# A change to a kernel

A Trainium2 kernel in raw Bass. Each change is traced through the code before it is run; then its result is given, and at the end why.

## The inputs

From the reference program:

~~~python
D_MODEL = 1024
BATCH = 1
SEQ = 256
DEPTH = 1
ATTN_HEADS = 8
ATTN_KV_HEADS = 2
ATTN_GROUP = ATTN_HEADS // ATTN_KV_HEADS
ATTN_HEAD_DIM = 64
ATTN_WIDTH = ATTN_HEADS * ATTN_HEAD_DIM
KV_WIDTH = ATTN_KV_HEADS * ATTN_HEAD_DIM
WINDOW = 128
ATTN_BLOCK = 128
HGRN_HEADS = 4
HGRN_DK = 128
HGRN_DV = 128
HGRN_WIDTH = HGRN_HEADS * HGRN_DK
HGRN_V_WIDTH = HGRN_HEADS * HGRN_DV
HGRN_CHUNK = 32
N_BRANCHES = 2
IN_WIDTH = ATTN_WIDTH + 2 * KV_WIDTH + 2 * HGRN_WIDTH + 2 * HGRN_V_WIDTH + N_BRANCHES * D_MODEL
PEER_HEADS = 8
PEER_N_KEYS = 128
PEER_N_EXPERTS = PEER_N_KEYS * PEER_N_KEYS
PEER_KEY_DIM = 128
PEER_TOPK = 16
PEER_TOKEN_BLOCK = 128
EPS = 1e-6
MASK_VALUE = -1e30
N_MEM = 256
D_MIX = D_MODEL
D_A = D_MIX // 4
D_B = D_MIX // 4
D_C = D_MIX // 2
H_A = 4
H_B = 4
H_C = 4
DH_A = D_A // H_A
DH_B = D_B // H_B
DH_C = D_C // H_C
CHUNK = 128
CONV_B = 31
CONV_C = 4
CONV_F = 3
N_XHEADS = 4
DH_X = D_MODEL // N_XHEADS
D_FF = ((8 * D_MODEL // 3 + 255) // 256) * 256
def setup_inputs(seed=0):
    out = dict(first_inputs(seed))
    for name, value in second_inputs(seed + 1).items():
        if name != "x":
            out[name + "_2"] = value
    return out
def setup_inputs(seed=0):
    import zlib
    import numpy as np
    out = dict(_drawn_inputs(seed))
    spreads = {}
    factors = {'hgrn_lb_logits': 3.351,
     'norm_mix_g_2': 2.989,
     'b_igate_2': 64.0,
     'ln_a_g_2': 8.0,
     'ln_a_b_2': 8.0,
     'conv_b_b_2': 4.061,
     'gn_b_g_2': 8.0,
     'gn_b_b_2': 8.0,
     'conv_c_b_2': 3.574,
     'hn_c_g_2': 7.824,
     'skip_c_2': 8.0,
     'norm_x_g_2': 8.0,
     'norm_mem_g_2': 8.0,
     'norm_ffn_g_2': 11.962,
     'conv_f_b_2': 17.227,
     'final_g_2': 7.844}
    for name, (base, spread) in spreads.items():
        noise = np.random.default_rng([zlib.crc32(name.encode()), seed]).standard_normal(out[name].shape)
        drawn = base * np.exp(spread * noise) if base else spread * noise
        out[name] = __import__('jax').numpy.asarray(drawn.astype(out[name].dtype))
    for name, factor in factors.items():
        out[name] = (out[name] * factor).astype(out[name].dtype)
    return out
~~~

## The kernel

This version passes the check below. Parts that the changes do not touch are left out, as marked.

~~~python
from contextlib import ExitStack
import numpy as np
import concourse.bass as bass
from concourse import mybir
ALU = mybir.AluOpType
ACT = mybir.ActivationFunctionType
F32 = mybir.dt.float32
F32R = mybir.dt.float32r
BF16 = mybir.dt.bfloat16
F16 = mybir.dt.float16
U32 = mybir.dt.uint32
I32 = mybir.dt.int32
AX = mybir.AxisListType.X
P = 128
D = 1024
T = 256
TB = 2
KD = D // P
DFF = 2816
EPS = 1e-6
# ... lines 21 to 28 left out
NG = 32
NJ = P // NG
NPK = P // NJ
TD = T - NG
# ... lines 33 to 88 left out
BASE, NU = {}, 0
for _name, _k in STREAMS:
    BASE[_name] = NU
# ... lines 92 to 109 left out
def on_pool(i):
# ... lines 111 to 114 left out
    if slot == BASE["w_xk"] or i in (BASE["w_pq"] + 1, BASE["w_up"] + 1):
        return True
    return BASE["w2_t"] + 6 <= slot < BASE["w2_t"] + 14
def low_table():
    out, n = [], {"lo_dve": 0, "lo_pool": 0}
    for i in range(NU):
        by = "lo_pool" if on_pool(i) else "lo_dve"
        n[by] += 1
        out.append((by, n[by]))
# ... lines 124 to 131 stand in the diff
SCALED0 = {1: 2, 5: 6}
B_TAPS = (2, 0, 0, 3, 6, 7, 7, 6)
U1_STEPS = (1,) * 13 + (2,)
SEMS = """
hi lo_dve lo_pool w acc0 acc1 acc2 ev_act ev_dve
n_sq n_sum n_rstd n_scaled n_scaled0 n_tr n_hi n_lo r_add r_part final half
sig lb_dve lb_act at_bias at_pe at_act at_dve hi_ev hg_pe hg_act hg_dve mg_sum mg_hi mg_lo
sc_pe sc_act rt_pe rt_act rt_dve g_og g_pe g_mul ca_hi ca_lo
wsT wg_hi wg_lo gr_pe gr_act gr_dve ma_pe ma_act ma_dve ma_pool mb_pe mb_act mb_dve mc_pe mc_act mc_dve
# ... lines 141 to 147 stand in the diff
        self.sem, self.n = sem, 0
    def __call__(self, ins):
        self.n += 1
        return ins.then_inc(self.sem, 1)
class Side:
    def __init__(self):
        self.lists, self.marks = [[], [], [], []], set()
    def step(self, n=1):
        for _ in range(n):
            for z in self.lists:
                went = False
                while z and not went:
                    try:
                        next(z[0])
                        went = True
                    except StopIteration:
                        z.pop(0)
# ... lines 165 to 170 left out
def build(nc, x, mem, wdram, keep_d, con0_d, con1_d, con2_d, keys_d, w2c_d, gf_d, gf2_d,
          gffn_d, utab, out):
    ctx = ExitStack()
    with ctx:
        def sb(name, n, dt=F32, c=ctx):
            return c.enter_context(nc.sbuf_tensor(name, [P, n], dt))
        def sem(name):
            return ctx.enter_context(nc.semaphore(name))
        banks = [ctx.enter_context(nc.psum_tensor(f"bank{i}", [P, 512], F32)) for i in range(8)]
        raw = [sb(f"raw{i}", UNIT) for i in range(NRAW)]
        whi = [sb(f"whi{i}", UNIT, F32R) for i in range(NSPL)]
# ... lines 182 to 189 stand in the diff
        with ExitStack() as c:
            wgp = (sb("wgh", 8 * 36, F32R, c), sb("wgl", 8 * 36, F32R, c))
        oh1 = sb("oh1", OB * P, F16)
        og_eq = sb("og_eq", OB * 64, F16)
        og = sb("og", 2 * OB * 64, F16)
        gate2 = sb("gate2", 2 * T, F16)
        row_b = sb("row_b", T, F16)
# ... lines 197 to 203 stand in the diff
        with ExitStack() as c:
            A2 = sb("A2", 32768, c=c)
        with ExitStack() as c:
            R3 = (sb("R3h", 4096, F32R, c), sb("R3l", 4096, F32R, c))
            A3 = sb("A3", 24576, c=c)
        A4 = sb("A4", 8192)
        R4 = (sb("R4h", 5632, F32R), sb("R4l", 5632, F32R))
# ... lines 211 to 217 left out
        def pick(tile, at, table):
# ... lines 219 to 222 left out
        def t3(ap, a):
            return ap.rearrange("p (a b) -> p a b", a=a)
        def t4(ap, a, b):
            return ap.rearrange("p (a b c) -> p a b c", a=a, b=b)
        def two(ap, n):
            return [t3(a, n) for a in ap]
# ... lines 229 to 233 left out
            return A2[:, at:at + n]
        at0 = NCON2 + D + 1536
        def a3(at, n):
            assert at0 + at + n <= 24576, (at, n)
# ... lines 238 to 244 stand in the diff
        q_s = a1(1536, 1024)
        f_s = a1(2560, 1024)
        hg_s = a1(3584, 1024)
        hi_s = a1(4608, 1024)
# ... lines 249 to 304 left out
        acts = t3(A2[:, 0:P * TD], P)
        hrep = a2(31744, 1024)
        pk_acc = hrep
        pk_idx = small[:, 16:16 + NPK].bitcast(U32)
        pk_gate, pk_dot, pk_co, pk_f = (small[:, o:o + NPK] for o in (48, 80, 112, 144))
        def pk_slot(g):
            return g % 3 if g < EARLY else 3 + g % 3
        def pk_buf(g):
# ... lines 313 to 322 stand in the diff
        mT = two(sub(R3, 2048, 4096), 8)
        assert 8192 + at0 + 2048 <= TD * 70 and 8192 + at0 + 4096 <= TD * 79
        C2 = pick(A3, 0, OFF2)
        gfin = A3[:, NCON2:NCON2 + D]
        wc = A3[:, NCON2 + D:NCON2 + D + 1536].rearrange("p (q h e) -> p q h e", q=3, h=4)
# ... lines 328 to 333 stand in the diff
        aT = t3(a3(6656, 512), 2)
        gT = t3(a3(7168, 512), 2)
        xcT = t3(a3(7680, 1024), 4)
        ocT = t3(a3(8704, 1024), 4)
        vg = a3(9728, 512)
        xcv = t3(a3(10240, 1024), 4)
        qTm = t3(a3(11264, 1024), 4)
        kTm = t3(a3(12288, 1024), 4)
        vn1 = a3(13312, 1032).rearrange("p (c h v) -> p c h v", c=2, h=4)
        rows = a3(14848, 2304)
# ... lines 344 to 364 left out
        qT2 = t3(a3(6144, 2048), 8)
        p2 = t4(a3(8192, 2048), 4, 2)
        pT2 = a3(10240, 2048).rearrange("p (a h t) -> p a h t", a=2, h=4)
        oT2 = yT
        sx = small[:, 200:248]
        xs = A4[:, 2048:4096]
        gF = A4[:, 0:1024]
        cF = A4[:, 1024:2048]
        gfin2 = A4[:, 6144:7168]
# ... lines 374 to 380 stand in the diff
            free = [None] * 8
            side, mid = Side(), Side()
            pair = [0]
            def use(b):
                if free[b]:
                    e.wait_ge(*free[b])
                free[b] = None
            def mm(o, l, r, st=True, sp_=True):
                return e.matmul(o, l, r, start=st, stop=sp_, skip_group_check=True)
            def three(o, a, b, start, stop):
                mm(o, a[0], b[0], start, False)
                mm(o, a[0], b[1], False, False)
                return mm(o, a[1], b[0], False, stop)
            def tr(o, i):
                k = i.shape[0]
                return e.transpose(o, i, ident[0:k, 0:k])
            def unit(i):
                by, n = LOW[i]
                e.wait_ge(s[by], n)
                return W(i)
# ... lines 401 to 404 left out
            def norm_pe(j, src, bks=(0, 1, 2, 3), spins=(0, 0)):
                for b in range(TB):
                    if spins[b]:
                        spin(spins[b], 7)
                    for k2 in range(4):
                        if b == 0:
                            use(bks[k2])
                        e.wait_ge(s["n_scaled"], SCALED[j] + 4 * b + k2 + 1)
                        for kk in range(2):
                            ins = tr(banks[bks[k2]][:, (kk * 2 + b) * P:(kk * 2 + b + 1) * P],
                                     src[:, b * D + (2 * k2 + kk) * P:b * D + (2 * k2 + kk + 1) * P])
                        ins.then_inc(s["n_tr"], 1)
                for k2 in range(4):
                    free[bks[k2]] = (s["n_lo"], 8 * j + 2 * k2 + 2)
            def norm_tile(j, src, b, k):
                if k % 2 == 0:
                    if b == 0 and j in SCALED0:
                        e.wait_ge(s["n_scaled0"], SCALED0[j] + k // 2 + 1)
                    else:
                        e.wait_ge(s["n_scaled"], SCALED[j] + (4 * b if j not in SCALED0 else 0) + k // 2 + 1)
                o = (k // 4 * 2 + b) * P
                ins = tr(banks[k % 4][:, o:o + P], src[:, b * D + k * P:b * D + (k + 1) * P])
                if b:
                    ins.then_inc(s["n_tr"], 1)
            def first_head(src, spins):
                def tile(b, k):
                    if k % 2 == 0:
                        if b == 0 and k < 4:
                            e.wait_ge(s["n_scaled0"], k // 2 + 1)
                        else:
                            e.wait_ge(s["n_scaled"], k // 2 - 1 if b == 0 else 3 + k // 2)
                    o = (k // 4 * 2 + b) * P
                    ins = tr(banks[k % 4][:, o:o + P], src[:, b * D + k * P:b * D + (k + 1) * P])
                    if b:
                        ins.then_inc(s["n_tr"], 1)
# ... lines 440 to 448 left out
                wa, wb = (two(W(i), KD) for i in range(2))
                e.wait_ge(s["lo_dve"], 1)
                for k in range(KD):
                    e.wait_ge(s["n_lo"], k + 1)
                    if k < 4:
                        tile(1, k + 4)
                    if k == 4:
                        e.wait_ge(s["hi"], 1)
# ... lines 457 to 472 left out
            def norm_head(j, src, u0, spins):
# ... lines 474 to 480 left out
                bk = 4 + pair[0] % 3
                use(bk)
                spin(spins[2], 7)
                for i in range(2):
                    wv = two(unit(u0 + i), KD)
                    for k in range(KD):
                        if i == 0:
                            e.wait_ge(s["n_lo"], 8 * j + k + 1)
# ... lines 489 to 498 left out
            def normed(j):
                return lambda k: e.wait_ge(s["n_lo"], 8 * j + 2 * (k // 2) + 2) if k % 2 == 0 else None
            def lin_T(u0, units, src, K, first=None, after=None, steps=(1,), c0=0):
                per = KD // K
                for u in range(units):
                    i = u0 + u
                    wv = [z.rearrange("p (n k c) -> p n k c", n=per, k=K) for z in unit(i)]
                    for j in range(per):
                        n = u * per + j
                        q = pair[0]
                        bk = 4 + q % 3
# ... lines 510 to 526 left out
            def lin_A(u0, src, K, N, bks, ready, pair=True, split=None):
# ... lines 528 to 538 left out
                for u in range(units - 2 if pair else units):
                    ready(u * per)
                    wv = [t3(z, per) for z in unit(u0 + u)]
                    block(u, 0, wv)
                    mid.step()
                    block(u, 1, wv).then_inc(s["w"], 1)
# ... lines 545 to 549 left out
                wa = [t3(z, per) for z in unit(u0 + units - 2)]
                wb = [t3(z, per) for z in unit(u0 + units - 1)]
                block(units - 2, 0, wa)
                block(units - 1, 0, wb).then_inc(s["acc0"], 1)
                if nh == 2:
                    block(units - 2, 1, wa, 0)
                    block(units - 1, 1, wb, 0).then_inc(s["acc1"], 1)
                    if split is not None:
                        for c in range(2):
                            if c:
                                e.wait_ge(s["r_add"], 4 * split + 1)
# ... lines 561 to 572 left out
                    else:
                        block(units - 2, 1, wa, 1).then_inc(s["w"], 1)
                        block(units - 1, 1, wb, 1).then_inc(s["w"], 1)
                else:
                    block(units - 2, 1, wa).then_inc(s["w"], 1)
                    block(units - 1, 1, wb).then_inc(s["w"], 1)
# ... lines 579 to 626 left out
            def hgrn_inner(z):
                e.wait_ge(s["hg_dve"], 12)
                bk = (7, 3)[z]
# ... lines 630 to 663 left out
            def hgrn():
# ... lines 665 to 689 left out
                for z in range(2):
                    e.wait_ge(s["hg_act"], 8 + z)
                    use(1 + z)
                    mm(banks[1 + z][:, :], C1("mean128"), h_sq[:, z * 512:(z + 1) * 512]).then_inc(s["hg_pe"], 1)
# ... lines 694 to 705 left out
            def gates(half):
                o1 = t4(oh1[:, :], OP, P)
                o2 = og[:, :].rearrange("p (m j i r) -> p m j i r", m=OP, j=2, r=2)
                for g in range(NGRP):
                    G = NGRP * half + g
                    bk = gate_bank(half, g)
                    yield
                    e.wait_ge(s["g_og"], G + 1)
                    use(bk)
                    for q in range(OB):
                        for j in range(2):
                            ins = mm(banks[bk][:, q * 64:(q + 1) * 64], o1[:, q // 2, :, q % 2], o2[:, q // 2, j, :, q % 2],
                                     j == 0, j == 1)
                    ins.then_inc(s["g_pe"], 1)
                    free[bk] = (s["g_mul"], G + 1)
                    yield
# ... lines 722 to 730 stand in the diff
                yield
                yield
                yield
                norm_pe(3, scr3, spins=(0, 4))
                yield
            def gate_rows():
                e.wait_ge(s["wg_lo"], 1)
                use(0)
# ... lines 739 to 751 left out
                tr(banks[1][:, 16:20], t0[:, P:T]).then_inc(s["gr_pe"], 1)
# ... lines 753 to 770 left out
            def mixer_b():
# ... lines 772 to 777 left out
                mm(banks[7][:, :], C2("mean64"), conv_o).then_inc(s["mb_pe"], 1)
# ... lines 779 to 782 left out
                mm(banks[7][:, :], C2("mean64"), conv_p).then_inc(s["mb_pe"], 1)
# ... lines 784 to 800 left out
            def mixer_c():
# ... lines 802 to 847 left out
                for h in range(4):
# ... lines 849 to 853 left out
                    mm(banks[h][:, 258:387], qTm[:, h, P:T], cn[:, h, :]).then_inc(s["hd_pe"], 1)
# ... lines 855 to 921 left out
            wv = [t3(z, KD) for z in unit(i)]
# ... lines 923 to 925 left out
            wv = [t3(z, KD) for z in unit(i + 1)]
# ... lines 927 to 945 left out
            lin_A(BASE["w_out"], mrg, KD, D, (0, 1, 2, 3), lambda k: e.wait_ge(s["mg_lo"], k // 2 + 1),
# ... lines 947 to 950 left out
            for b in range(TB):
                for g in range(4):
                    e.wait_ge(s["ev_act"], PAIR_FREED[PAIR["w_pq"] + 2 * g + 1][1])
                    use(g)
                    for q in range(4):
                        ins = mm(banks[g][:, q * P:(q + 1) * P], qT[:, 4 * g + q, b * P:(b + 1) * P],
                                 keys[:, (4 * g + q) * P:(4 * g + q + 1) * P])
                    ins.then_inc(s["sc_pe"], 1)
                    free[g] = (s["sc_act"], 4 * b + g + 1)
            side.lists[0] += [routing(0), routing(1)]
            lin_T(BASE["u"], 62, hTv, KD, steps=U1_STEPS, c0=NG)
            side.drain()
# ... lines 963 to 1005 stand in the diff
            e.wait_ge(s_con2, 16)
            side.drain()
            side.lists[2].append(gate_rows())
            lin_T(BASE["w2_t"], 2, hTv, KD, normed(3))
            lin_T(BASE["w2_t"] + 2, 2, hTv, KD)
            side.lists[0].append(mixer_b())
            side.lists[1].append(mixer_c())
            lin_T(BASE["w2_t"] + 4, 8, hTv, KD)
            bv = 4 + pair[0] % 3
            use(bv)
            for i in range(2):
                wv = [t3(z, 4) for z in unit(BASE["w2_v"] + i)]
# ... lines 1018 to 1058 left out
            lin_A(BASE["w_down"], aF, 22, D, (0, 1, 2, 3), lambda k: e.wait_ge(s["ff_lo"], k + 1), split=4)
        def act_program(e):
# ... lines 1061 to 1063 left out
            def act(o, i, func, **kw):
                return e.activation(o, i, func, **kw)
            def hi(i):
                if i >= NU:
                    return
                e.wait_ge(s_raw[i % NRAW], 16 * (i // NRAW + 1))
                if i >= NSPL:
                    e.wait_ge(s["w"], i - NSPL + 1)
                act(W(i)[0], raw[i % NRAW][:, :], ACT.Copy).then_inc(s["hi"], 1)
            def squares(src, scratch, b, h):
                o = b * D + h * 512
                act(scratch[:, o:o + 512], src[:, o:o + 512], ACT.Square, scale=float(D ** -0.5),
                    accum_out=small[:, 4 * b + h:4 * b + h + 1]).then_inc(s["n_sq"], 1)
            def residual_squares(r, scratch, blocks=range(TB)):
                for b in blocks:
                    for h in range(2):
                        e.wait_ge(s["r_add"], 4 * r + 2 * b + h + 1)
                        squares(xres, scratch, b, h)
            def part_squares(r, scratch):
                for b, h, n in ((0, 0, 512), (0, 1, 512), (1, 0, 512), (1, 1, 256)):
                    if n == 512:
                        e.wait_ge(s["r_add"], 4 * r + 2 * b + h + 1)
# ... lines 1086 to 1088 left out
                    act(scratch[:, o:o + n], xres[:, o:o + n], ACT.Square, scale=float(D ** -0.5),
                        accum_out=small[:, 4 * b + h:4 * b + h + 1]).then_inc(s["n_sq"], 1)
            def scaled0(r, dst, n=4):
                e.wait_ge(s["n_rstd"], 2 * r + 1)
                for c in range(n):
                    act(dst[:, c * 256:c * 256 + 256], xres[:, c * 256:c * 256 + 256], ACT.Copy, scale=small[:, 2:3]
                        ).then_inc(s["n_scaled0"], 1)
            def norm_hi_tiles(j, gname, tiles=range(KD)):
                for k in tiles:
                    e.wait_ge(s["n_tr"], 8 * j + k + 1)
                    o = k // 4 * 256
# ... lines 1100 to 1106 stand in the diff
                        scale=K_(gname, k, k + 1)).then_inc(s["n_hi"], 1)
            def lin_T(u0, units, evict, after=None, per=1, steps=(1,)):
                for u in range(units):
                    i = u0 + u
                    hi(i + 2)
# ... lines 1112 to 1212 left out
            def routing(b):
# ... lines 1214 to 1218 left out
                for _ in range(8):
                    yield
            def cut_acts(n):
                if n > 127:
                    return
# ... lines 1224 to 1230 stand in the diff
                for b in range(TB):
                    for h in range(2):
                        squares(memx, mscr, b, h)
                        yield
                for _ in range(4):
# ... lines 1236 to 1247 stand in the diff
                        squares(xres, scr3, b, h)
                    yield
                yield
                for k2 in range(4):
                    norm_hi(3, "g_mix2", hTv, k2)
# ... lines 1253 to 1392 left out
            act(W(0)[0][:, 512:UNIT], raw[0][:, 512:UNIT], ACT.Copy).then_inc(s["hi"], 1)
# ... lines 1394 to 1398 left out
            act(W(1)[0][:, 512:UNIT], raw[1][:, 512:UNIT], ACT.Copy).then_inc(s["hi"], 1)
# ... lines 1400 to 1445 left out
            def gelu(n0):
                def f(n, pb):
                    if TD * (n0 + n + 2) > 15872:
                        e.wait_ge(s["rt_dve"], 8)
                    if TD * (n0 + n + 2) > 16896:
                        e.wait_ge(s["pk_used"], EARLY)
                    act(acts[:, n0 + n:n0 + n + 2, :], pb[:, :, 0:TD], ACT.Gelu).then_inc(s["ev_act"], 1)
                return f
            def rep_h(u):
                if REP_AT < u < REP_AT + NJ:
                    q = slice(NG * (u - REP_AT), NG * (u - REP_AT + 1))
                    e.wait_ge(s["pk_rep"], 1)
                    act(hrep[q, :], hrep[0:NG, :], ACT.Copy).then_inc(s["pk_rep"], 1)
# ... lines 1459 to 1462 left out
                if u == 64:
                    cut_acts(0)
                    cut_acts(1)
            lin_T(BASE["u"] + 62, 66, gelu(62), first_cuts)
# ... lines 1467 to 1473 stand in the diff
                if n == 126:
                    continue
# ... lines 1476 to 1482 stand in the diff
            hi(BASE["w_xk"] + 3)
            e.wait_ge(s["w"], BASE["w_xk"] + 2)
            copy_to(kT2)(0, t3(banks[4 + pair[0] % 3][:, :], 2))
            pair[0] += 1
            side.step()
            lin_T(BASE["w_xk"] + 2, 4, copy_to(kT2, 2))
# ... lines 1489 to 1544 left out
            def ffn_rest(u):
                if u % 2 == 0 and 2 <= u < 46:
# ... lines 1547 to 1549 left out
                    act(gF[:, z:z + T], cF[:, z:z + T], ACT.Gelu, bias=K_("cfb", j, j + 1)).then_inc(s["ff_g"], 1)
# ... lines 1551 to 1561 left out
            for i in range(3):
# ... lines 1563 to 1570 left out
                act(z, z, ACT.Copy, scale=small[:, 4 * (i // 2) + 2:4 * (i // 2) + 3]).then_inc(s["f_act"], 1)
            e.wait_ge(s["f_act"], 3)
            e.dma_start(out[P:2 * P, 0:512], xg[:, D:D + 512]).then_inc(s_out, 16)
        def dve_program(e):
# ... lines 1575 to 1577 left out
            def again():
                e.wait_ge(own.sem, own.n)
            def ts(o, i, s1, s2, op0, op1=ALU.bypass):
                if s2 is None:
                    return e.tensor_scalar(o, i, s1, None, op0)
                return e.tensor_scalar(o, i, s1, s2, op0, op1)
            def tt(o, a, b, op):
                return e.tensor_tensor(o, a, b, op)
            def stt(o, a, z, b, op0, op1, **kw):
                return e.scalar_tensor_tensor(o, a, z, b, op0, op1, **kw)
            def lo(i):
                if i < NU and LOW[i][0] == "lo_dve":
                    e.wait_ge(s["hi"], i + 1)
                    h, l = W(i)
                    tt(l, raw[i % NRAW][:, :], h.bitcast(F32), ALU.subtract).then_inc(s["lo_dve"], 1)
            def rms_sum(r, b):
                st = small[:, 4 * b:4 * b + 4]
                e.wait_ge(s["n_sq"], 4 * r + 2 * b if r else b + 1)
                ts(st[:, 3:4], st[:, 0:1], st[:, 1:2], EPS, ALU.add, ALU.add).then_inc(s["n_sum"], 1)
            def scaled(r, src, dst, b, part=range(4)):
                e.wait_ge(s["n_rstd"], 2 * r + b + 1)
                for c in part:
                    o = b * D + c * 256
                    ts(dst[:, o:o + 256], src[:, o:o + 256], small[:, 4 * b + 2:4 * b + 3], None, ALU.mult
                       ).then_inc(s["n_scaled"], 1)
# ... lines 1603 to 1605 left out
            def norm_lo(j, gname, dst, k2, bks=(0, 1, 2, 3)):
                e.wait_ge(s["n_hi"], 8 * j + 2 * k2 + 2)
                for kk in range(2):
                    k = 2 * k2 + kk
                    stt(dst[1][:, k, :], banks[bks[k2]][:, kk * 256:(kk + 1) * 256], K_(gname, k, k + 1),
                        dst[0][:, k, :].bitcast(F32), ALU.mult, ALU.subtract).then_inc(s["n_lo"], 1)
            def add(stage, b0, last, b, h):
                e.wait_ge(*((s["acc0"], ACC0[stage]), (s["acc1"], ACC1[stage]), (s["w"], last))[b * (h + 1)])
                o = b * D + h * 512
                tt(xres[:, o:o + 512], banks[b0 + 2 * b + h][:, :], xres[:, o:o + 512], ALU.add).then_inc(s["r_add"], 1)
            def add_and_sum(stage, b0, last, r):
                add(stage, b0, last, 0, 0)
                add(stage, b0, last, 0, 1)
                add(stage, b0, last, 1, 0)
                rms_sum(r, 0)
                add(stage, b0, last, 1, 1)
            def part_add_and_sum(stage, b0, last, r, scratch):
# ... lines 1623 to 1625 left out
                if r == 7:
                    e.wait_ge(s_gf2, 16)
                    for h in range(2):
                        c = slice(512 * h, 512 * h + 512)
                        e.wait_ge(s["r_add"], 4 * at + h + 1)
                        tt(xg[:, c], xres[:, c], gfin2[:, c], ALU.mult).then_inc(s["f_xg"], 1)
# ... lines 1632 to 1639 left out
                tt(z, banks[b0][:, 0:256], z, ALU.add).then_inc(s["r_add"], 1)
                e.wait_ge(s["r_add"], 4 * at + 4)
                own(stt(scratch[:, D + 768:2 * D], z, 1.0 / D, z, ALU.mult, ALU.mult, accum_out=small[:, 8:9]))
                again()
                st = small[:, 4:8]
                e.wait_ge(s["n_sq"], 4 * r + 2)
                own(ts(small[:, 9:10], st[:, 0:1], st[:, 1:2], EPS, ALU.add, ALU.add))
                again()
                tt(st[:, 3:4], small[:, 8:9], small[:, 9:10], ALU.add).then_inc(s["n_sum"], 1)
# ... lines 1649 to 1651 left out
            def norm_lo_tiles(j, gname, tiles=range(KD)):
                for k in tiles:
                    e.wait_ge(s["n_hi"], 8 * j + k + 1)
                    o = k // 4 * 256
                    stt(hTv[1][:, k, :], banks[k % 4][:, o:o + 256], K_(gname, k, k + 1), hTv[0][:, k, :].bitcast(F32),
                        ALU.mult, ALU.subtract).then_inc(s["n_lo"], 1)
# ... lines 1658 to 1698 left out
            def attention(blk):
# ... lines 1700 to 1715 left out
                ts(mx, mx, -1.0, None, ALU.mult).then_inc(s["at_dve"], 1)
# ... lines 1717 to 1732 left out
                tt(z[1], t3(banks[(2, 0)[blk]][:, :], 4), z[0].bitcast(F32), ALU.subtract).then_inc(s["at_dve"], 1)
                yield
            def hgrn():
# ... lines 1736 to 1759 left out
                tt(h_kd.rearrange("p (n c) -> p n c", c=32), bl.to_broadcast([P, 32, 32]),
                   h_b.rearrange("p (n c) -> p n c", c=32), ALU.subtract).then_inc(s["hg_dve"], 1)
# ... lines 1762 to 1801 left out
                for z in range(2):
                    e.wait_ge(s["hg_pe"], 14 + z)
                    ts(h_b[:, z * 512:(z + 1) * 512], banks[1 + z][:, :], EPS, None, ALU.add).then_inc(s["hg_dve"], 1)
# ... lines 1805 to 1814 left out
                tt(yhT[1].rearrange("p a b -> p (a b)"), yo, yhT[0].rearrange("p a b -> p (a b)").bitcast(F32),
                   ALU.subtract).then_inc(s["hg_dve"], 1)
# ... lines 1817 to 1847 left out
            def routing(b):
# ... lines 1849 to 1872 left out
                tt(t3(bex, 8), bv, bv[:, :, 0:1].to_broadcast([P, 8, 16]), ALU.subtract).then_inc(s["rt_dve"], 1)
                yield
                for q in range(2):
                    ps = t3(posf[:, q * P:(q + 1) * P], 8)
                    part = [P, 2, 16, 16]
# ... lines 1878 to 1910 left out
                tt(g2[:, :, 1, :], gt, g2[:, :, 0, :], ALU.subtract).then_inc(s["rt_dve"], 1)
                if b == 0:
# ... lines 1913 to 1917 left out
                    e.tensor_copy(pk_idx, pk_f).then_inc(s["pk_idx"], 1)
                yield
            def pick_u(u):
                if u == REP_AT:
                    e.wait_ge(s_gffn, 16)
                    e.wait_ge(s["r_add"], 4)
                    e.wait_ge(s["n_rstd"], 3)
                    z = hrep[0:NG, :]
                    stt(z, xres[0:NG, 0:D], small[0:NG, 2:3], z, ALU.mult, ALU.mult).then_inc(s["pk_rep"], 1)
                if u in DOT_AT:
                    g = DOT_AT.index(u)
                    if g == 0:
                        e.wait_ge(s["pk_rep"], NJ)
                    e.wait_ge(*pk_landed(g))
                    z = pk_buf(g)
                    stt(z, z, 1.0, hrep, ALU.mult, ALU.mult, accum_out=pk_dot[:, g:g + 1]).then_inc(s["pk_used"], 1)
            def pick_v(n):
                if n == ACC_AT[0] - 2:
                    e.wait_ge(s["pk_act"], 1)
                    own(tt(pk_co, pk_co, pk_gate, ALU.mult))
                if n in ACC_AT:
                    i = ACC_AT.index(n)
                    e.wait_ge(*pk_landed(NPK + i))
# ... lines 1941 to 1944 left out
                    else:
                        e.wait_ge(s["pk_used"], NPK + i)
                        ins = stt(pk_acc, z, c, pk_acc, ALU.mult, ALU.add)
                    ins.then_inc(s["pk_used"], 1)
            def gates(half):
# ... lines 1950 to 1970 left out
                def weigh(g):
                    G, t = NGRP * half + g, g * OB
                    e.wait_ge(s["ev_act"], PAIR_FREED[PAIR["u"] + 31 + 32 * half][1])
# ... lines 1974 to 1981 left out
                    yield
                    yield
                weigh(NGRP - 1)
            def cut_acts(n):
# ... lines 1986 to 1997 stand in the diff
                e.wait_ge(s_mem, 32)
                for b in range(TB):
                    norm_scale(2, memx, mscr, b)
                    yield
                yield
# ... lines 2003 to 2014 stand in the diff
                final_scale(3, gfin, 1)
                rms_sum(4, 0)
                rms_sum(4, 1)
                scaled(4, xres, scr3, 0)
                yield
                scaled(4, xres, scr3, 1)
                yield
                yield
                for k2 in range(4):
                    norm_lo(3, "g_mix2", hTv, k2)
            def gate_rows():
# ... lines 2026 to 2028 left out
                ts(t0, banks[0][32:36, 0:256], C2("bf")[0:4, :], None, ALU.add).then_inc(s["gr_dve"], 1)
# ... lines 2030 to 2033 left out
                tt(t1, lf, t1, ALU.subtract).then_inc(s["gr_dve"], 1)
# ... lines 2035 to 2057 left out
                ts(t0[:, P:T], pm[:, P:T], -1.0, mm_[:, P - 1:P], ALU.mult, ALU.add).then_inc(s["gr_dve"], 1)
# ... lines 2059 to 2064 left out
            def mixer_a():
# ... lines 2066 to 2072 left out
                for z, o in zs:
                    again()
                    ts(o[:, 8:9], o[:, 7:8], LN_EPS, None, ALU.add).then_inc(s["ma_dve"], 1)
# ... lines 2076 to 2097 left out
                tt(yT[1][:, 0:2, :], ya, yT[0][:, 0:2, :].bitcast(F32), ALU.subtract).then_inc(s["ma_dve"], 1)
                side.marks.add("y_a")
                yield
            def mixer_b():
# ... lines 2102 to 2130 left out
                tt(conv_o, conv_o, banks[7][:, :], ALU.subtract).then_inc(s["mb_dve"], 1)
                yield
                e.wait_ge(s["mb_pe"], 2)
                ts(conv_p, banks[7][:, :], LN_EPS, None, ALU.add).then_inc(s["mb_dve"], 1)
# ... lines 2135 to 2145 left out
            def mixer_c():
# ... lines 2147 to 2202 left out
                ts(hq, hq, LN_EPS, None, ALU.add).then_inc(s["hd_dve"], 1)
# ... lines 2204 to 2227 left out
                for j in range(2):
                    e.wait_ge(s["hd_act"], 19 + j)
                    y = [a[:, 4 + 2 * j:6 + 2 * j, :] for a in yT]
                    tt(y[1], xcT[:, 2 * j:2 * j + 2, :], y[0].bitcast(F32), ALU.subtract).then_inc(s["hd_dve"], 1)
                side.marks.update(("y_c0", "y_c1"))
                yield
            def cross():
                for h2 in range(2):
                    while pair[0] - PAIR["w_xq"] < 2 * (h2 + 1):
                        yield
                    for b in range(TB):
# ... lines 2239 to 2243 left out
                        ts(nm, mx, -1.0 / 16.0, None, ALU.mult).then_inc(s["cr_dve"], 1)
# ... lines 2245 to 2251 left out
                    for i in range(2):
# ... lines 2253 to 2255 left out
                        tt(y[1], t3(banks[i][:, :], 2), y[0].bitcast(F32), ALU.subtract).then_inc(s["cr_dve"], 1)
                        side.marks.add(f"o{h}")
                    yield
            for b, landed in enumerate([s_in, s_in2]):
                e.wait_ge(landed, 16)
                o = b * D + 512
                stt(scr[:, o:o + 512], xres[:, o:o + 512], 1.0 / D, xres[:, o:o + 512], ALU.mult, ALU.mult,
                    accum_out=small[:, 4 * b + 1:4 * b + 2]).then_inc(s["x_sq"], 1)
# ... lines 2264 to 2269 left out
            tt(l[:, 0:512], raw[0][:, 0:512], h[:, 0:512].bitcast(F32), ALU.subtract).then_inc(s["lo_dve"], 1)
            e.wait_ge(s_keep, 16)
            norm_lo_tiles(0, "g_mix")
            e.wait_ge(s["hi"], 2)
            h, l = W(1)
            tt(l[:, 512:UNIT], raw[1][:, 512:UNIT], h[:, 512:UNIT].bitcast(F32), ALU.subtract).then_inc(s["lo_dve"], 1)
# ... lines 2276 to 2280 left out
            tt(lbs[:, 8:12], l1, lbs[:, 0:4], ALU.subtract).then_inc(s["lb_dve"], 1)
# ... lines 2282 to 2324 left out
            own(e.tensor_copy(banks[7][:, 0:16], K_("iota16")))
            own(e.tensor_copy(t3(iota_b[:, :], P), K_("iota").unsqueeze(2).to_broadcast([P, P, 2])))
            side.lists[0] += [routing(0), routing(1)]
            lin_T(BASE["u"], 62, before=pick_u, steps=U1_STEPS)
            side.drain()
# ... lines 2330 to 2343 stand in the diff
                pick_v(n)
                if n == 126:
                    continue
                side.step()
# ... lines 2348 to 2350 left out
            side.step()
            lin_T(BASE["w_xk"], 6)
# ... lines 2353 to 2355 left out
            tt(wgp[1][:, :], C2("wgate"), wgp[0][:, :].bitcast(F32), ALU.subtract).then_inc(s["wg_lo"], 1)
# ... lines 2357 to 2419 left out
            stt(z, z, small[:, 6:7], gfin2[:, 512:D], ALU.mult, ALU.mult).then_inc(s["final"], 1)
        def pool_program(e):
            side = Side()
            own = Own(s["own_pool"])
            def lo(i):
                if i < NU and LOW[i][0] == "lo_pool":
                    e.wait_ge(s["hi"], i + 1)
                    h, l = W(i)
                    e.tensor_tensor(l, raw[i % NRAW][:, :], h.bitcast(F32), ALU.subtract).then_inc(s["lo_pool"], 1)
            def rstd(r, blocks=range(TB)):
                for b in blocks:
                    st = small[:, 4 * b:4 * b + 4]
                    e.wait_ge(s["n_sum"], 2 * r + b + 1)
                    e.tensor_tensor(st[:, 2:3], st[:, 3:4], mhalf, ALU.pow).then_inc(s["n_rstd"], 1)
            def gather(g):
                if g == 0:
                    e.wait_ge(s["pk_idx"], 1)
                if g == EARLY:
                    e.wait_ge(s["rt_dve"], 8)
                if g >= 3 and not EARLY <= g < EARLY + 3:
                    e.wait_ge(s["pk_used"], g - 2)
# ... lines 2441 to 2471 left out
            e.wait_ge(s["hi"], 1)
# ... lines 2473 to 2489 left out
            e.wait_ge(s["n_scaled"], 10)
# ... lines 2491 to 2517 left out
            e.wait_ge(s["n_scaled"], 38)
# ... lines 2519 to 2522 left out
            e.wait_ge(s["r_add"], 19)
            e.tensor_tensor(xg[:, D:D + 512], xres[:, D:D + 512], gfin2[:, 0:512], ALU.mult).then_inc(s["f_xd"], 1)
            rstd(7, (1,))
        def sp_program(e):
# ... lines 2527 to 2541 left out
            e.dma_start(xres[:, 0:D], x[0:P, :]).then_inc(s_in, 16)
            e.dma_start(xres[:, D:2 * D], x[P:2 * P, :]).then_inc(s_in2, 16)
# ... lines 2544 to 2558 left out
            e.wait_ge(s["ca_lo"], 70)
# ... lines 2560 to 2568 left out
            e.wait_ge(s["r_add"], 16)
# ... lines 2570 to 2575 left out
            e.dma_start(out[P:2 * P, 512:D], xres[:, D + 512:2 * D]).then_inc(s_out, 16)
# ... lines 2577 to 2579 left out
        def _(e):
            sp_program(e)
        @block.tensor
        def _(e):
            pe_program(e)
        @block.vector
        def _(e):
            dve_program(e)
        @block.scalar
        def _(e):
            act_program(e)
        @block.gpsimd
        def _(e):
# ... lines 2593 to 2615 left out
def tiles_T(w):
    K, N = w.shape[0] // P, w.shape[1] // P
# ... lines 2618 to 2620 left out
def tiles_A(w):
    K, N = w.shape[0] // P, w.shape[1]
# ... lines 2623 to 2642 left out
    s["w_out"] = tiles_A(a["w_out"][0])
# ... lines 2644 to 2652 left out
    s["w2_out"] = tiles_A(a["w_out_2"][0])
    s["w_xk"] = tiles_T(a["w_xkv_2"][0][:, 0:768])
# ... lines 2655 to 2657 left out
    s["w_xo"] = tiles_A(a["w_xo_2"][0])
    up = tiles_T(a["w_up_2"][0])
    s["w_up"] = np.ascontiguousarray(up.reshape(2, 22, P, UNIT).transpose(1, 0, 2, 3).reshape(44, P, UNIT))
    s["w_down"] = tiles_A(a["w_down_2"][0])
# ... lines 2662 to 2708 left out
~~~

## The check

Each version is built for the chip and then run in the instruction-level simulator with its race detector on. The run must end, and the outputs must be finite and agree with the reference within bounds. A version can fail by a data race, a semaphore race, a deadlock, NaN or inf, wrong values, a read of memory that it has not written, or a refusal by the build. The simulator fills memory that was never written with NaN and refuses most reads of bytes that still belong to an earlier tile.

## Change 1, to the kernel above

~~~diff
--- before.py
+++ after.py
@@ -124,8 +124,8 @@
     return out
 LOW = low_table()
 UNITS = [(name, i) for name, k in STREAMS for i in range(k)]
-ACC0 = {name: i + 1 for i, name in enumerate(("w_out", "v", "w2_out", "w_xo", "w_down"))}
-ACC1 = {name: i + 1 for i, name in enumerate(("w_out", "v", "w2_out", "w_xo", "w_down"))}
+ACC0 = {name: i + 1 for i, name in enumerate(("w_out", "w2_out", "w_xo", "w_down"))}
+ACC1 = {name: i + 1 for i, name in enumerate(("w_out", "w2_out", "w_xo", "w_down"))}
 ACC2 = {name: i + 1 for i, name in enumerate(("w_out", "w_xo", "w_down"))}
 PARTS = {0: 1, 3: 2, 4: 3}
 SCALED = (0, 6, 10, 18, 26, 34)
@@ -141,7 +141,7 @@
 hd_pe hd_act hd_dve hd_pool mask xv_ev cr_pe cr_act cr_dve
 ff_a ff_c ff_g ff_h ff_lo
 own_act own_dve own_pool zeros x_sq hi_half lo_half lo_first f_xg f_xd f_act hd_mask
-pk_idx pk_rep pk_used pk_act
+pk_idx pk_rep pk_used pk_act v_tile v_b v_sum v_tr
 """.split()
 class Own:
     def __init__(self, sem):
@@ -182,8 +182,8 @@
         wlo = [sb(f"wlo{i}", UNIT, F32R) for i in range(NSPL)]
         keep = sb("keep", NKEEP)
         xres = sb("xres", 2048)
-        hTh = sb("hTh", 2048, F32R)
-        hTl = sb("hTl", 2048, F32R)
+        hT = sb("hT", 4096, F32R)
+        hTh, hTl = hT[:, 0:2048], hT[:, 2048:4096]
         small = sb("small", 256)
         with ExitStack() as c:
             iT = sb("iT", 3 * T, c=c)
@@ -197,7 +197,7 @@
         col_b = sb("col_b", T, F16)
         iota_b = sb("iota_b", P * 2, F16)
         zero_b = sb("zero_b", P, BF16)
-        first_cut = (sb("first_h", 2 * T, F32R), sb("first_l", 2 * T, F32R))
+        first_cut = sb("first_cut", 4 * T, F32R)
         with ExitStack() as c:
             A1 = sb("A1", 24576, c=c)
             R1 = (sb("R1h", 4096, F32R, c), sb("R1l", 4096, F32R, c))
@@ -238,7 +238,7 @@
             return A3[:, at0 + at:at0 + at + n]
         K_ = pick(keep, 0, KOFF)
         ident = K_("ident")
-        hTv = (t3(hTh[:, :], KD), t3(hTl[:, :], KD))
+        hTv = (t3(hTh, KD), t3(hTl, KD))
         xk_end = BASE["w_xk"]
         aqT = t3(a1(0, 1280), 5)
         av = a1(1280, 256)
@@ -313,10 +313,15 @@
             return a2((26112, 27136, 16896, 28672, 29696, 30720)[pk_slot(g)], 1024)
         def pk_landed(g):
             return s_pick[pk_slot(g)], 16 * ((g if g < EARLY else g - EARLY) // 3 + 1)
+        def both_cuts(n):
+            z, o = (first_cut, n * T) if n < 2 else (hT, n % 8 * T)
+            return t3(z[:, :], 2)[:, :, o:o + TD]
         def cut(part, n):
-            if n < 2:
-                return t3(first_cut[part][:, :], 2)[:, n, :]
-            return t3((hTh, hTl)[part][:, :], 8)[:, n % 8, :]
+            return both_cuts(n)[:, part, :]
+        v_banks = (0, 1, 2, 3, 5, 6, 4, 4)
+        out_banks = ((7, 0), (1, 2))
+        def v_cols(k):
+            return 256 if k == KD - 1 else 0
         memx = a3(0, 2048)
         mscr = a3(2048, 2048)
         yT = two(sub(R3, 0, 2048), 8)
@@ -328,6 +333,8 @@
         kT2 = t3(memx, 8)
         v2 = mscr
         scr3 = a3(4096, 2048)
+        vT = t3(a3(6144, 2048), 8)
+        vb = t3(a3(8192, 1536), 6)
         hm = a3(4096, 1024)
         hm2 = a3(5120, 1024)
         uT = t3(a3(6144, 512), 2)
@@ -374,7 +381,7 @@
         xg = A4[:, 4096:5632]
         aF = two((R4[0][:, :], R4[1][:, :]), 22)
         def gate_bank(half, g):
-            return 4 * half + (g + 3 * half) % 4
+            return 7 if half else g % 4
         def W(i):
             return whi[i % NSPL][:, :], wlo[i % NSPL][:, :]
         def pe_program(e):
@@ -722,9 +729,16 @@
             def mem_norm():
                 for _ in range(4 + 2 + 2):
                     yield
-                norm_pe(2, mscr, (4, 5, 6, 7))
-                yield
-                for _ in range(4):
+                for k2 in range(4):
+                    use(7)
+                    for b in range(TB):
+                        e.wait_ge(s["n_scaled"], SCALED[2] + 4 * b + k2 + 1)
+                        for kk in range(2):
+                            ins = tr(banks[7][:, (kk * 2 + b) * P:(kk * 2 + b + 1) * P],
+                                     mscr[:, b * D + (2 * k2 + kk) * P:b * D + (2 * k2 + kk + 1) * P])
+                        ins.then_inc(s["n_tr"], 1)
+                    free[7] = (s["n_lo"], 16 + 2 * k2 + 2)
+                    yield
                     yield
             def bridge():
                 yield
@@ -963,43 +977,61 @@
             lin_T(BASE["u"] + 62, G_DENSE - 62, hTv, KD, c0=NG)
             side.lists[0] += [gates(0), gates(1)]
             lin_T(BASE["u"] + G_DENSE, P - G_DENSE, hTv, KD, c0=NG)
-            for i in range(4):
-                use(i)
-            for n in range(128):
+            def down(n, w, k):
+                bk, o = banks[v_banks[k]], v_cols(k) + NG
+                h, l = (z[:, k, :] for z in w)
+                two_cuts, one = both_cuts(n), cut(0, n)
+                if k < 6:
+                    mm(bk[:, o:o + 2 * TD], h, two_cuts, n == 0, False)
+                    return mm(bk[:, o:o + TD], l, one, False, False)
+                mm(bk[:, o:o + TD], h, one, n == 0 and k == 6, False)
+                mm(bk[:, o:o + TD], h, cut(1, n), False, False)
+                return mm(bk[:, o:o + TD], l, one, False, False)
+            def turn(k):
+                e.wait_ge(*((s["v_sum"], k + 1) if k < 6 else (s["v_b"], 7)))
+                for b in range(TB):
+                    bk = out_banks[k // 4][b]
+                    if k % 4 == 0:
+                        use(bk)
+                    ins = tr(banks[bk][:, k % 4 * P:(k % 4 + 1) * P], vT[:, k, b * P:(b + 1) * P])
+                ins.then_inc(s["v_tr"], 1)
+            for n in range(126):
+                wv = two(unit(BASE["v"] + n), KD)
+                e.wait_ge(s["ca_lo"], n + 1)
+                for k in range(KD):
+                    if n == 0 and k < 7:
+                        use(v_banks[k])
+                    ins = down(n, wv, k)
+                ins.then_inc(s["w"], 1)
                 if n == 62:
                     side.drain()
-                if n == 126:
-                    continue
-                both = [n] if n < 126 else [126, 127]
-                wv = [unit(BASE["v"] + m) for m in both]
-                for m in both:
-                    e.wait_ge(s["ca_lo"], m + 1)
-                if m == 127:
-                    e.wait_ge(s["pk_used"], 2 * NPK)
-                    for h in range(2):
-                        mm(banks[h][0:NG, :], K_("pick"), pk_acc[:, h * 512:(h + 1) * 512], False, False)
-                def down(b, m, h):
-                    w = wv[m - both[0]]
-                    return three(banks[2 * b + h][:, :], [cut(z, m)[:, b * P:(b + 1) * P] for z in range(2)],
-                                 [z[:, h * 512:(h + 1) * 512] for z in w], m == 0, m == 127)
-                for m in both:
-                    for h in range(2):
-                        ins = down(0, m, h)
-                if n < 126:
-                    for h in range(2):
-                        ins = down(1, n, h)
-                    ins.then_inc(s["w"], 1)
-                else:
-                    ins.then_inc(s["acc0"], 1)
-                    down(1, 126, 0)
-                    down(1, 127, 0).then_inc(s["acc1"], 1)
-                    down(1, 126, 1).then_inc(s["w"], 1)
-                    down(1, 127, 1).then_inc(s["w"], 1)
                 side.step()
                 if n == MEM_AT:
                     side.lists[0].append(mem_norm())
-            for i in range(4):
-                free[i] = (s["r_add"], 4 + i + 1)
+            wa, wb = (two(unit(BASE["v"] + n), KD) for n in (126, 127))
+            e.wait_ge(s["ca_lo"], 128)
+            e.wait_ge(s["pk_used"], 2 * NPK)
+            free[0], free[1], free[2] = ((s["v_sum"], k + 1) for k in range(3))
+            for k in range(KD):
+                mm(banks[v_banks[k]][:, v_cols(k):v_cols(k) + NG], pk_acc[:, k * P:(k + 1) * P], K_("pick"), False, False)
+                ins = down(126, wa, k)
+                if k == KD - 1:
+                    ins.then_inc(s["w"], 1)
+                    ins = down(127, wb, k)
+                    ins.then_inc(s["w"], 1)
+                else:
+                    down(127, wb, k).then_inc(s["v_tile"], 1)
+                if k >= 2:
+                    turn(k - 2)
+            turn(6)
+            turn(7)
+            side.step()
+            for k in (3, 4, 5):
+                free[v_banks[k]] = (s["v_sum"], k + 1)
+            free[4] = (s["v_b"], 7)
+            for h in range(2):
+                for b in range(TB):
+                    free[out_banks[h][b]] = (s["r_add"], 4 + 2 * h + b + 1)
             side.lists[0].append(bridge())
             side.step()
             lin_T(BASE["w_xk"], 6, mT, KD, lambda k: e.wait_ge(s["n_lo"], 24) if k == 0 else None)
@@ -1100,7 +1132,7 @@
                     act(hTv[0][:, k, :], banks[k % 4][:, o:o + 256], ACT.Copy, scale=K_(gname, k, k + 1)
                         ).then_inc(s["n_hi"], 1)
             def norm_hi(j, gname, dst, k2, bks=(0, 1, 2, 3)):
-                e.wait_ge(s["n_tr"], 8 * j + 4 + k2 + 1)
+                e.wait_ge(s["n_tr"], 8 * j + (4 + k2 + 1 if j != 2 else 2 * k2 + 2))
                 for kk in range(2):
                     k = 2 * k2 + kk
                     act(dst[0][:, k, :], banks[bks[k2]][:, kk * 256:(kk + 1) * 256], ACT.Copy,
@@ -1224,7 +1256,7 @@
                 e.wait_ge(s["g_mul"], NGRP if n < 64 else 2 * NGRP)
                 if n >= 2:
                     e.wait_ge(s["w"], BASE["v"] + max(n - 7, 0))
-                act(cut(0, n)[:, NG:T], acts[:, n, :], ACT.Copy).then_inc(s["ca_hi"], 1)
+                act(cut(0, n), acts[:, n, :], ACT.Copy).then_inc(s["ca_hi"], 1)
             def mem_norm():
                 e.wait_ge(s_mem, 32)
                 e.wait_ge(s["ca_lo"], 79)
@@ -1236,12 +1268,15 @@
                     yield
                 yield
                 for k2 in range(4):
-                    norm_hi(2, "g_mem2", mT, k2, (4, 5, 6, 7))
+                    norm_hi(2, "g_mem2", mT, k2, (7, 7, 7, 7))
+                    yield
                     yield
             def bridge():
-                for b in range(TB):
-                    residual_squares(1, scr3, (b,))
-                    yield
+                for i, (h, b) in enumerate(((0, 0), (0, 1), (1, 0), (1, 1))):
+                    e.wait_ge(s["r_add"], 4 + i + 1)
+                    squares(xres, scr3, b, h)
+                    if i % 2:
+                        yield
                 for b in range(TB):
                     for h in range(2):
                         e.wait_ge(s["final"], 2 * b + h + 1)
@@ -1467,7 +1502,8 @@
             e.wait_ge(s["pk_used"], NPK)
             act(pk_co, pk_dot, ACT.Gelu).then_inc(s["pk_act"], 1)
             for n in range(128):
-                hi(BASE["v"] + n + 2)
+                if n < 127:
+                    hi(BASE["v"] + n + 2)
                 if n == 62:
                     side.drain()
                 cut_acts(n + 2)
@@ -1476,7 +1512,13 @@
                 side.step()
                 if n == MEM_AT:
                     side.lists[0].append(mem_norm())
+            for k in range(6):
+                e.wait_ge(s["v_tile"], k + 1)
+                act(vb[:, k, NG:T], banks[v_banks[k]][:, T:T + TD], ACT.Copy).then_inc(s["v_b"], 1)
+            e.wait_ge(s["w"], BASE["v"] + 128)
+            act(vT[:, 6:8, :], t3(banks[v_banks[6]][:, :], 2), ACT.Copy).then_inc(s["v_b"], 1)
             side.lists[0].append(bridge())
+            hi(BASE["w_xk"] + 1)
             hi(BASE["w_xk"] + 2)
             side.step()
             side.step()
@@ -1986,12 +2028,7 @@
                 if n > 127:
                     return
                 e.wait_ge(s["ca_hi"], n + 1)
-                if n == 2:
-                    for z in (hTh, hTl):
-                        own(e.memset(t3(z[:, :].bitcast(F32), 8)[:, :, 0:NG], 0.0))
-                    again()
-                tt(cut(1, n)[:, NG:T], acts[:, n, :], cut(0, n)[:, NG:T].bitcast(F32), ALU.subtract
-                   ).then_inc(s["ca_lo"], 1)
+                tt(cut(1, n), acts[:, n, :], cut(0, n).bitcast(F32), ALU.subtract).then_inc(s["ca_lo"], 1)
             def mem_norm():
                 for _ in range(4):
                     yield
@@ -2003,12 +2040,30 @@
                 yield
                 yield
                 for k2 in range(4):
-                    norm_lo(2, "g_mem2", mT, k2, (4, 5, 6, 7))
+                    norm_lo(2, "g_mem2", mT, k2, (7, 7, 7, 7))
+                    yield
                     yield
             def bridge():
-                add_and_sum("v", 0, BASE["v"] + 128, 3)
-                yield
-                rms_sum(3, 1)
+                def total(k):
+                    e.wait_ge(s["v_b"], k + 1)
+                    tt(vT[:, k, :], banks[v_banks[k]][:, 0:T], vb[:, k, :], ALU.add).then_inc(s["v_sum"], 1)
+                def add_turned(h, b):
+                    e.wait_ge(s["v_tr"], 4 * h + 4)
+                    z = xres[:, b * D + h * 512:b * D + (h + 1) * 512]
+                    tt(z, banks[out_banks[h][b]][:, :], z, ALU.add).then_inc(s["r_add"], 1)
+                again()
+                for k in range(6):
+                    total(k)
+                add_turned(0, 0)
+                add_turned(0, 1)
+                add_turned(1, 0)
+                add_turned(1, 1)
+                for b in range(TB):
+                    st = small[:, 4 * b:4 * b + 4]
+                    e.wait_ge(s["n_sq"], 13 + b)
+                    ts(st[:, 3:4], st[:, 0:1], st[:, 1:2], EPS, ALU.add, ALU.add).then_inc(s["n_sum"], 1)
+                lo(BASE["w_xk"] + 1)
+                yield
                 e.wait_ge(s_gf, 16)
                 final_scale(3, gfin, 0)
                 yield
@@ -2330,14 +2385,13 @@
             lin_T(BASE["u"] + 62, G_DENSE - 62, before=lambda u: pick_u(u + 62))
             side.lists[0] += [gates(0), gates(1)]
             lin_T(BASE["u"] + G_DENSE, P - G_DENSE, before=lambda u: pick_u(u + G_DENSE))
-            for z in first_cut:
-                own(e.memset(t3(z[:, :].bitcast(F32), 2)[:, :, 0:NG], 0.0))
-            again()
             cut_acts(0)
             cut_acts(1)
-            e.wait_ge(s["w"], BASE["v"])
             for n in range(128):
-                lo(BASE["v"] + n + 2)
+                if n < 127:
+                    lo(BASE["v"] + n + 2)
+                if n == 125:
+                    own(e.memset(vb[:, :, 0:NG], 0.0))
                 if n == 62:
                     side.drain()
                 cut_acts(n + 2)
~~~

### Trace

1. Hunks in order.
- ACC0/ACC1 lose "v"; SEMS gains `v_tile v_b v_sum v_tr`.
- hTh/hTl become halves of one `hT`; `first_cut` becomes one tile of 1024 columns.
- `both_cuts`, `v_banks`, `out_banks`, `v_cols` are new (`cut` is rewritten), as are `vT` a3(6144,2048) and `vb` a3(8192,1536).
- `gate_bank` uses bank 7 for half 1. PE `mem_norm` uses bank 7 alone.
- The PE v loop computes the transposed product into banks 0-6, then turns it back into banks 7,0,1,2.
- ACT: `norm_hi` count for j=2, cut width, `mem_norm` pacing, `bridge` order, the `hi` calls, the vb/vT copies.
- DVE: cuts without memsets, `mem_norm` pacing, `bridge`, a vb memset at n=125, the moved `lo`.

2. ACC tables. PE no longer increments acc0/acc1 for "v", so w_out, w2_out, w_xo, w_down become 1 to 4. The reader that named "v", `add_and_sum("v", ...)`, is gone. Any literal acc wait would be in omitted lines.

3. Cut layout. T=256, TD=224. `t3(z,2)[:, :, o:o+TD]` gives hi and lo parts 512 apart in first_cut (o=0, 256) and 2048 apart in hT (o=n%8*256). The ACT and DVE writes are [P,224], equal to `acts[:, n, :]`. The removed memsets zeroed columns 0:NG of each cut; does anything still read them? `down` reads only `both_cuts` and `cut`, both 224 wide. Slot reuse: n=10 writes slot 2 after `w >= v+3`, and unit 2's increment makes w=v+3. n=2 waits w>=v, so the last u read of hT is over. DVE writes the lo part after ca_hi n+1, hence after the same wait.

4. Accumulation. For k=0, `mm(bk[:, 32:480], h, two_cuts, n==0)` puts h·hi in 32:256 and h·lo in 256:480, and l·hi adds to 32:256. N=448 is within a bank. The moving operand is [P,2,224] against a flat 448 output; element counts agree. At k=6 and k=7 bank 4 holds 32:256 and 288:512. Does the second group lose its start? Only k=6 at n=0 starts; the PSUM page of the Trainium skill says first_mm clears bits over the whole bank, so k=7 then overwrites and later accumulates. The pick matmul writes 0:32 (256:288 for k=7) with bits clear, so it overwrites. It needs lhsT=pk_acc[:,128 columns], rhs=pick [P,32], giving [dim, token], which is right.

5. Banks at n=0: `use` is called for 0,1,2,3,5,6,4, so it waits for half-0 gates and the u evictions. Half-1 gates sit on 7, outside the v banks. With one bank, `use(7)` waits g_mul of the previous group before the next. Could this cycle? DVE's `weigh` trails by one group (`weigh(NGRP-1)` at the end). After PE finishes unit n, DVE can go through step n+1, since lo(v+n+3) needs only w about v+n+1. A cycle would need a second half-1 gate inside the u loop, where `weigh` waits the last u eviction; G_DENSE and lines 1974-1981 are left out. The printed steps show no cycle.

6. mem_norm. PE yields 8 times, so k2=0 falls in call 9 and k2=1 in call 11. ACT and DVE each yield 9 times, so k2=0 falls in call 10 and k2=1 in call 12. PE call 11 waits n_lo 18, from DVE call 10, which waits ACT call 10, which waits PE call 9. n_tr now rises by two per k2, and ACT waits 16+2·k2+2: 18, 20, 22, 24. Bank 7 is rewritten only after n_lo, which follows both the ACT and DVE reads. The last pieces fall near MEM_AT+16; all three engines have 127 steps in the phase. MEM_AT itself is left out.

7. w and hi in the tail. The loop leaves w=v+126. PE then needs units 126 and 127 (hi at n=125), ca_lo 128 and pk_used. ACT at n=126 runs hi(v+128), waiting w >= v+129-NSPL; NSPL is left out, and three slots makes that v+126, met before the tail. hi(v+129) would need v+127, signalled only at k=7 after turns that depend on ACT; the change skips it at n=127 and issues it after the vT copy. The deferred `lo(w_xk+1)` moved likewise into DVE's bridge.

8. Tail handshake. k=0: v_tile 1; ACT copies bank 0 columns 256:480 to vb, v_b 1; DVE adds bank 0 and vb, v_sum 1; PE after k=2 runs turn(0), which waits v_sum 1. Middle: turn(3) follows k=5 and waits v_sum 4, needing v_tile 4, already out. End: k=7 gives w v+127 and v+128 before turn(5), ACT fills vT[6:8] after w v+128, and turn(6) and turn(7) wait v_b 7. No cycle appears.

9. Does turn collide with readers? turn(0) uses bank 7 (n_lo 24) and bank 0 (v_sum 1, after both ACT and DVE have read it). turn(4) uses 1 and 2 after v_sum 2 and 3. DVE's add from 7 and 0 waits v_tr 4, when PE has left those banks; from 1 and 2 it waits v_tr 8. ACT and DVE read different banks, since total(k) waits v_b k+1.

10. vb and vT bytes. vb columns 0:32 are memset at n=125, and `again()` at bridge start covers them before total(0). ACT writes 32:256. The memset lies at A2 offset 16384+at0 and up; the existing assert bounds at0 by 5408, so vb ends by 23328, within acts tile 104. DVE has already waited ca_hi 127, so ACT's reads there are over. vT lies below it; its ACT write follows w v+128, hence ca_lo 128, so DVE's cut reads are over too. pk_acc at 31744 is clear of both.

11. Residual order. add_turned gives r_add 5 (b0,h0), 6 (b1,h0), 7 (b0,h1), 8 (b1,h1). ACT's squares follow that order, with n_sq 11 to 14. Block 0 is complete at 13 and block 1 at 14: `wait_ge(n_sq, 13+b)` matches. ACT reaches i=2,3 in its second consecutive `side.step`, so DVE's single-call wait is met. The hi calls before them need raw slots freed by earlier DVE lows, not by DVE's late lo, provided NRAW is at least 2. Frees: bank 7 at 5, 0 at 6, 1 at 7, 2 at 8, as `4+2*h+b+1`.

12. Forecast weighing: no certain fault was found. The remaining risks are hidden schedule constants (G_DENSE, MEM_AT, NSPL), which could give a deadlock, and the builder's view of the three-dimensional moving operand. The riskiest new access is PE's overwrite of bank 0 by turn(0), closed by `free[0]` on v_sum 1. A pass is expected.

Verdict before the run: it passes the check (chance of passing: 78 in 100).

### Result

The version passed the check.

## Why change 1 passed

A near version failed with a data race:

~~~text
PsumBankConflict: PSUM bank conflict (core 0): DVE READ(bank4) and the earlier PE WRITE(bank4) both use PSUM bank 4, partitions 0-31, and nothing orders them: the earlier instruction is PE instruction #8111 and engine DVE is only synchronized with PE instructions through #8102.
Prior Instruction I-9919 :  PE Matmult out=[dt.float32@bank4_set+288:[[512, 128], [1, 224]]] in=[dt.float32r@hT_set+1792:[[4096, 128], [1, 224]], dt.float32r@wlo1_set+896:[[1024, 128], [1, 128]]] start_tensor_calc=False stop_tensor_calc=False tile_size=(128, 128) tile_position=(0, 0)  update:S[s_w]++1
[cut]
~~~

From that version to this one (the hunks that bear on the fault; one other is left out):

~~~diff
--- before.py
+++ after.py
@@ -989,5 +989,5 @@
                 return mm(bk[:, o:o + TD], l, one, False, False)
             def turn(k):
-                e.wait_ge(s["v_sum"], k + 1)
+                e.wait_ge(*((s["v_sum"], k + 1) if k < 6 else (s["v_b"], 7)))
                 for b in range(TB):
                     bk = out_banks[k // 4][b]
@@ -1029,5 +1029,5 @@
             for k in (3, 4, 5):
                 free[v_banks[k]] = (s["v_sum"], k + 1)
-            free[4] = (s["v_sum"], 8)
+            free[4] = (s["v_b"], 7)
             for h in range(2):
                 for b in range(TB):
@@ -1516,4 +1516,6 @@
                 e.wait_ge(s["v_tile"], k + 1)
                 act(vb[:, k, NG:T], banks[v_banks[k]][:, T:T + TD], ACT.Copy).then_inc(s["v_b"], 1)
+            e.wait_ge(s["w"], BASE["v"] + 128)
+            act(vT[:, 6:8, :], t3(banks[v_banks[6]][:, :], 2), ACT.Copy).then_inc(s["v_b"], 1)
             side.lists[0].append(bridge())
             hi(BASE["w_xk"] + 1)
@@ -2044,12 +2046,6 @@
             def bridge():
                 def total(k):
-                    bk, o = banks[v_banks[k]], v_cols(k)
-                    if k < 6:
-                        e.wait_ge(s["v_b"], k + 1)
-                        ins = tt(vT[:, k, :], bk[:, 0:T], vb[:, k, :], ALU.add)
-                    else:
-                        e.wait_ge(*((s["v_tile"], 7), (s["w"], BASE["v"] + 128))[k - 6])
-                        ins = e.tensor_copy(vT[:, k, :], bk[:, o:o + T])
-                    ins.then_inc(s["v_sum"], 1)
+                    e.wait_ge(s["v_b"], k + 1)
+                    tt(vT[:, k, :], banks[v_banks[k]][:, 0:T], vb[:, k, :], ALU.add).then_inc(s["v_sum"], 1)
                 def add_turned(h, b):
                     e.wait_ge(s["v_tr"], 4 * h + 4)
@@ -2060,7 +2056,5 @@
                     total(k)
                 add_turned(0, 0)
-                total(6)
                 add_turned(0, 1)
-                total(7)
                 add_turned(1, 0)
                 add_turned(1, 1)
~~~

The weakest place is bank 4, which holds two output tiles: `v_banks` ends in `4, 4`, with tile 6 in columns 0:256 and tile 7 in 256:512. Disjoint columns do not separate engines. The PSUM page of the Trainium skill forbids TensorE and another engine from using one bank × quadrant at once.

The near version's `total(6)` waited only for `v_tile` 7, the end of tile 6, and then read bank 4 with DVE while PE was free to write tile 7 there. The message names the late write: output at column 288, weights at `wlo1` + 896 (k = 7), `hT` + 1792 (n = 127), update `s_w`. By count, #8102 is the matmul carrying `v_tile` 7. Two transposes of `turn(4)`, one pick matmul and six `down` matmuls then reach #8111. The reader is likely `total(6)`, since `total(7)` waited for `BASE["v"] + 128`.

Here `e.wait_ge(s["w"], BASE["v"] + 128)` stands before one ACT copy of both halves, so the read follows that last write. DVE no longer reads bank 4 in the bridge. `turn(6)`, `turn(7)` and `free[4]` wait for `v_b` 7, which that copy raises.

On a chip. No chip run of this version is shown, and a pass in the simulator leaves that open.

The trace in hindsight. The forecast was right. Step 8 decided it: ACT fills vT[6:8] after w reaches v+128, and the last turns wait for `v_b` 7. That order closes the bank 4 risk, but step 8 treats it only as a handshake. Step 9 asks about collisions and omits bank 4, and step 12 ranks bank 0 as riskiest, so the real danger was never tested as a collision.



Steps 5 and 7 and part of step 6 rested on left-out lines: G_DENSE and lines 1974-1981, NSPL, MEM_AT. Step 11's raw-slot remark rested on the unseen NRAW. The pass settles, for the simulator, the possible cycle on bank 7 and the build's acceptance of the three-dimensional moving operand.

To carry over. When a change packs two accumulated tiles into one PSUM bank × quadrant, check that another engine's read of the first tile waits for the last matmul of the second, or that the second tile's matmuls wait for that read, since disjoint columns of one bank × quadrant still collide.
